# A change to a kernel

A Trainium2 kernel in raw Bass. Each change is traced through the code before it is run; then its result is given, and at the end why.

## The inputs

From the reference program:

~~~python
D_MODEL = 1024
BATCH = 1
SEQ = 1024
DEPTH = 2
DEC_BATCH = 8
DEC_SEQ = 1
PAST_LEN = 1024
PAGE_SIZE = 128
MIX_W = D_MODEL
POOL_W = MIX_W // 2
POOL_WINDOWS = (2, 4, 8, 16)
POOL_GROUPS = len(POOL_WINDOWS)
POOL_GC = POOL_W // POOL_GROUPS
POOL_HIST = max(POOL_WINDOWS) - 1
ATTN_W = MIX_W - POOL_W
HEAD_DIM = 64
VDIM = 2 * HEAD_DIM
N_HEADS = ATTN_W // VDIM
IN_W = POOL_W + 3 * ATTN_W
D_FF = 2816
CONV_W = 3
ROPE_THETA = 10000.0
Q_BLOCK = 128
EPS = 1e-6
kernel_name = "hymba_pool_diffattn_convffn_step"
F32 = jnp.float32
_drawn_inputs = setup_inputs
def setup_inputs(seed: int = 0) -> dict:
    key = jax.random.key(seed)
    ks = jax.random.split(key, 24)
    n = lambda i, shape: jax.random.normal(ks[i], shape, F32)
    n_pages = PAST_LEN // PAGE_SIZE
    n_used = DEC_BATCH * n_pages
    n_pool = n_used + max(1, n_used // 4)
    page_table = jax.random.permutation(ks[0], n_pool)[:n_used].reshape(DEC_BATCH, n_pages).astype(jnp.int32)
    return {
        "x_prompt": n(1, (BATCH, SEQ, D_MODEL)),
        "x_sample": n(2, (DEC_BATCH, DEC_SEQ, D_MODEL)),
        "cache_k": n(3, (DEPTH, n_pool, PAGE_SIZE, N_HEADS, VDIM)),
        "cache_v": n(4, (DEPTH, n_pool, PAGE_SIZE, N_HEADS, VDIM)),
        "state_pool": n(5, (DEPTH, DEC_BATCH, POOL_HIST, POOL_W)),
        "state_conv": n(6, (DEPTH, DEC_BATCH, CONV_W - 1, D_FF)),
        "page_table": page_table,
        "norm1_g": 1.0 + 0.02 * n(7, (DEPTH, D_MODEL)),
        "w_in": n(8, (DEPTH, D_MODEL, IN_W)) * D_MODEL ** -0.5,
        "pool_w": n(9, (DEPTH, POOL_GROUPS, POOL_GC, POOL_GC)) * POOL_GC ** -0.5,
        "pool_scale": 1.0 + 0.1 * n(10, (DEPTH, POOL_W)),
        "lam_q1": 0.1 * n(11, (DEPTH, HEAD_DIM)),
        "lam_k1": 0.1 * n(12, (DEPTH, HEAD_DIM)),
        "lam_q2": 0.1 * n(13, (DEPTH, HEAD_DIM)),
        "lam_k2": 0.1 * n(14, (DEPTH, HEAD_DIM)),
        "subln_g": 1.0 + 0.02 * n(15, (DEPTH, VDIM)),
        "w_out": n(16, (DEPTH, MIX_W, D_MODEL)) * MIX_W ** -0.5,
        "norm2_g": 1.0 + 0.02 * n(17, (DEPTH, D_MODEL)),
        "w_up": n(18, (DEPTH, D_MODEL, 2 * D_FF)) * D_MODEL ** -0.5,
        "conv_w": n(19, (DEPTH, CONV_W, D_FF)) * CONV_W ** -0.5,
        "conv_b": 0.01 * n(20, (DEPTH, D_FF)),
        "w_down": n(21, (DEPTH, D_FF, D_MODEL)) * D_FF ** -0.5,
        "final_g": 1.0 + 0.02 * n(22, (D_MODEL,)),
    }
def setup_inputs(seed=0):
    import zlib
    import numpy as np
    out = dict(_drawn_inputs(seed))
    spreads = {}
    factors = {'subln_g': 4.849, 'conv_b': 21.941, 'final_g': 8.065, 'norm2_g': 2.806}
    for name, (base, spread) in spreads.items():
        noise = np.random.default_rng([zlib.crc32(name.encode()), seed]).standard_normal(out[name].shape)
        drawn = base * np.exp(spread * noise) if base else spread * noise
        out[name] = __import__('jax').numpy.asarray(drawn.astype(out[name].dtype))
    for name, factor in factors.items():
        out[name] = (out[name] * factor).astype(out[name].dtype)
    return out
~~~

## The kernel

This version passes the check below. Parts that the changes do not touch are left out, as marked.

~~~python
import math
from contextlib import ExitStack
import numpy as np
import concourse.bass as bass
from concourse import mybir
F32 = mybir.dt.float32
F32R = mybir.dt.float32r
I32 = mybir.dt.int32
BF16 = mybir.dt.bfloat16
ALU = mybir.AluOpType
ACT = mybir.ActivationFunctionType
AX_X = mybir.AxisListType.X
P = 128
D_MODEL, SEQ, DEPTH, DEC_BATCH = 1024, 1024, 2, 8
PAST_LEN, PAGE_SIZE = 1024, 128
N_PAGES = PAST_LEN // PAGE_SIZE
RUN = 8
GROUPS = PAGE_SIZE // RUN
assert GROUPS * N_PAGES == P and RUN == N_PAGES
POOL_W, POOL_WINDOWS, POOL_HIST = 512, (2, 4, 8, 16), 15
N_HEADS, HEAD_DIM = 4, 64
VDIM = 2 * HEAD_DIM
# ... lines 23 to 26 left out
T = SEQ + DEC_BATCH
NT = 3
TW = T // NT
KC = D_MODEL // P
FC = D_FF // P
QT_N = SEQ // P
# ... lines 33 to 37 left out
ORDER = [7, 0, 6, 1, 5, 2, 4, 3]
SOFTMAX_STEP = 1
WEIGHTS_STEP = 3
VALUES_AT = {4: (0, 1), 5: (2, 3), 6: (4, 5), 7: (6, 7)}
def rounds(i):
    return [list(range(a, min(a + 4, i + 1))) for a in range(0, i + 1, 4)]
def head_uses():
    g, t = [("u",), ("q",), ("k",), ("qb", 0), ("qb", 1), ("y",), ("v",)], ["state", "uout"]
    t += [("k", 0), ("k", 1), "small"]
    g += [("wg", m) for m in range(KC)]
    t += [("v", 0), ("v", 1)]
    g += [("s", 0, 0), ("s", 0, 1)]
# ... lines 50 to 57 stand in the diff
        if s == SOFTMAX_STEP:
            g.append(("soft",))
    t += [("o", QT_N - 1), ("o", QT_N)]
    g += [("wh", m) for m in range(KC)]
    return {k: n for n, k in enumerate(g)}, {k: n for n, k in enumerate(t)}
HG, HT = head_uses()
G_HEAD, T_HEAD, O_HEAD = len(HG), len(HT), QT_N + 1
assert G_HEAD % 2 == 0
G_SETUP = 10
G_FFN = 2 + KC
G0_HEADS = 1
G0_NORM2 = G0_HEADS + G_HEAD * N_HEADS
G0_A0 = G0_NORM2 + 1
G0_FFN = G0_A0 + 1
G_LAYER = G0_FFN + G_FFN * (FC - 1) + G_FFN - 1
assert G_LAYER % 2 == 0
# ... lines 74 to 78 left out
SAMPLES = QT_N - 1
def out_rows(n):
    return (SEQ, DEC_BATCH) if n == SAMPLES else (ORDER[min(n, QT_N - 1)] * P, P)
CON = {}
for _name, _width in (("ident", P), ("ones", P), ("causal", P), ("delta", 64), ("rowsel", 8), ("sign", 2),
# ... lines 84 to 93 left out
PAR_W = sum(n for _, n in PAR.values())
# ... lines 95 to 103 left out
    put("rowsel", np.tile(np.eye(8), (2, 1)), slice(0, 16))
# ... lines 105 to 124 left out
def hybrid_decoder_kernel(nc, x_prompt, x_sample, cache_k, cache_v, state_pool, state_conv, page_table, norm1_g, w_in,
# ... lines 126 to 129 left out
    with ExitStack() as ctx:
        def sb(name, shape, dt=F32):
            return ctx.enter_context(nc.sbuf_tensor(name, shape, dt))
        def sem(name):
            return ctx.enter_context(nc.semaphore(name))
# ... lines 135 to 161 left out
        lam = sb("lam", [P, 16])
# ... lines 163 to 167 left out
        bank = ctx.enter_context(nc.psum_tensor("bank", [P, 8, 512], F32))
        t_bank = bank[:, 6, :]
        o_bank = bank[:, 7, :]
        p_bank = bank[:, 2, :]
        s_bank = bank[:, 5, :]
        table_in, rope_in, params_in, lam_in_s, pages_in = sem("table_in"), sem("rope_in"), sem("params_in"), sem("lam_landed"), sem("pages_in")
        x_in = [sem(f"x_in{i}") for i in range(QT_N + 1)]
        w_in_s = [sem(f"w_landed{i}") for i in range(SLOTS)]
        page_in = [sem(f"page_landed{i}") for i in range(4)]
        pw_in, sp_in, sc_in = sem("pool_w_landed"), sem("state_pool_landed"), sem("state_conv_landed")
        k_out_s, v_out_s, small_out, u_out_s = sem("k_stored"), sem("v_stored"), sem("small_stored"), sem("u_stored")
        conv_out_s, pool_copy, y_out = sem("conv_stored"), sem("pool_copied"), sem("y_stored")
        g_full, g_free = [sem("group0_full"), sem("group1_full")], [sem("group0_free"), sem("group1_free")]
        t_full, t_free = sem("tbank_full"), sem("tbank_free")
        p_full, p_free = sem("pbank_full"), sem("pbank_free")
        o_full, o_free = sem("obank_full"), sem("obank_free")
        w_hi_done, w_lo_done = sem("w_hi_done"), sem("w_lo_done")
        sq_done, acc_done, y_done, hi_done = sem("sq_done"), sem("acc_done"), sem("y_done"), sem("act_hi_done")
        lo_pool, lo_dve = sem("act_lo_pool"), sem("act_lo_dve")
        pool_d, roped, diag_done = sem("pool_d_done"), sem("roped"), sem("diag_done")
        y_hi_done, k_mul, k_red = sem("pool_y_hi_done"), sem("k_multiplied"), sem("k_reduced")
        att_bias, att_a, att_sq, mix_hi_done = sem("att_bias"), sem("att_weights"), sem("att_squares"), sem("mix_hi_done")
# ... lines 190 to 195 stand in the diff
        dve_step, act_step, lam_sum, lam_exp = sem("dve_step"), sem("act_step"), sem("lam_sum"), sem("lam_exp")
        def c_(name, rows=slice(None)):
            a, w = CON[name]
            return con[rows, a:a + w]
        def sl(n, width):
            return slice(n, n + width) if isinstance(n, int) else bass.ds(n, width)
        def c_at(name, n, width=1, rows=slice(None)):
            a, _ = CON[name]
# ... lines 204 to 207 left out
        ident, ones = c_("ident"), c_("ones")
# ... lines 209 to 216 left out
        def grp(p):
            return bank[:, 3 * p:3 * p + 3, :]
        def grp3(p):
            return bank[:, 3 * p:3 * p + 3, 0:TW]
        def tiles(ap):
            return ap.rearrange("p (a b) -> p a b", a=NT)
# ... lines 223 to 229 left out
        spread = rot[:, 0:512].rearrange("p (j b a) -> p j b a", j=N_PAGES, b=8)
# ... lines 231 to 236 left out
        soft = bq[0:16, 0:1025]
# ... lines 238 to 241 left out
        sel8, diag8 = small[0:16, 24:32], small[0:16, 32:40]
        soft_m, soft_nb, soft_l, soft_cf = (small[0:16, 40:41], small[0:16, 41:42], small[0:16, 42:43],
# ... lines 244 to 258 left out
        def full(eng, u):
            eng.wait_ge(g_full[u[0]], u[1] + 1)
        def released(eng, u):
            eng.wait_ge(g_free[u[0]], u[1] + 2)
# ... lines 263 to 271 left out
        def _(sp):
# ... lines 273 to 278 left out
            for j in range(N_PAGES):
                sp.dma_start(pages[j * GROUPS:(j + 1) * GROUPS, :],
                             page_table[j:j + 1, :].broadcast_to([GROUPS, DEC_BATCH])).then_inc(pages_in, 16)
# ... lines 282 to 292 left out
            for n, v in enumerate((lam_q1, lam_k1, lam_q2, lam_k2)):
                src = v.rearrange("l d -> (l d)").rearrange("(a n) -> a n", a=1).broadcast_to([P, DEPTH * HEAD_DIM])
# ... lines 295 to 444 left out
        def _(act):
# ... lines 446 to 467 left out
            with act.Fori(0, DEPTH) as l:
# ... lines 469 to 471 left out
                with act.Fori(0, N_HEADS) as h:
                    it = l * N_HEADS + h
                    ug = lambda name: use_head(l, h, name)
                    ta = lambda name: t_head(l, h, name)
# ... lines 476 to 494 left out
                    act.wait_ge(t_full, ta("uout") + 1)
                    act.wait_ge(u_out_s, it * 32)
                    act.activation(u_out[:, :], t_bank[0:POOL_HIST, 0:P], ACT.Copy).then_inc(act_step, 1)
                    act.activation(us_out[:, :], t_bank[0:8, P:2 * P], ACT.Copy).then_inc(t_free, 1)
                    act.wait_ge(t_free, ta("uout") + 2)
                    act.dma_start(pool_new_prompt[l, 0, :, bass.ds(h * P, P)], u_out[:, :]).then_inc(u_out_s, 16)
# ... lines 501 to 504 left out
                    for n in range(2):
                        full(act, ug(("qb", n)))
                        act.activation(bq[:, n * 512:(n + 1) * 512], grp(ug(("qb", n))[0])[:, 0, :], ACT.Copy
                                       ).then_inc(g_free[ug(("qb", n))[0]], 1)
                    hi(5, ug(("k",)))
                    full(act, ug(("y",)))
                    act.activation(tiles(mix_hi[:, :]), grp3(ug(("y",))[0]), ACT.Copy,
                                   scale=p_at("pool_scale", l, h)).then_inc(y_hi_done, 1)
                    full(act, ug(("v",)))
                    act.wait_ge(roped, it * 2 + 2)
                    act.activation(rot[:, T:T + 8], grp(ug(("v",))[0])[:, NT - 1, TW - 8:TW], ACT.Copy
                                   ).then_inc(act_step, 1)
                    act.activation(tiles(v_T), grp3(ug(("v",))[0]), ACT.Copy).then_inc(g_free[ug(("v",))[0]], 1)
                    act.wait_ge(v_out_s, it * 16)
                    for r in range(2):
                        act.wait_ge(t_full, ta(("k", r)) + 1)
                        act.activation(k_tok[:, 4 * r:4 * r + 4, :], t_bank.rearrange("p (a b) -> p a b", a=4), ACT.Copy
                                       ).then_inc(t_free, 1)
                    act.wait_ge(t_free, ta(("k", 1)) + 2)
                    act.dma_start(k_new_prompt[l, 0, :, :, h, :].rearrange("t p d -> p t d"), k_tok[:, :, :]
                                  ).then_inc(k_out_s, 16)
                    act.wait_ge(t_full, ta("small") + 1)
                    act.wait_ge(small_out, it * 32)
                    act.activation(ks_out[:, :], t_bank[0:8, 0:P], ACT.Copy).then_inc(act_step, 1)
                    act.activation(v_dup[:, :], t_bank[0:16, P:2 * P], ACT.Copy).then_inc(t_free, 1)
                    act.wait_ge(t_free, ta("small") + 2)
# ... lines 531 to 534 left out
                    for r in range(2):
                        act.wait_ge(t_full, ta(("v", r)) + 1)
                        act.activation(v_tok[:, 4 * r:4 * r + 4, :], t_bank.rearrange("p (a b) -> p a b", a=4), ACT.Copy
                                       ).then_inc(t_free, 1)
                    act.wait_ge(t_free, ta(("v", 1)) + 2)
# ... lines 540 to 542 left out
                    def exps(s):
                        width = (ORDER[s] + 1) * P
                        for c in range(2):
                            act.wait_ge(att_bias, it * 2 * QT_N + 2 * s + c + 1)
                            p = ug(("s", s, c))[0]
                            src = bank[:, 3 * p:3 * p + 2, :].rearrange("p a b -> p (a b)")[:, 0:width]
                            act.activation(probs[s % 2][:, c, 0:width], src, ACT.Exp,
                                           bias=stat[:, s % 2, 2 + c:3 + c], scale=HEAD_DIM ** -0.5,
                                           accum_out=stat[:, s % 2, 4 + c:5 + c]).then_inc(g_free[p], 1)
                    def squares(s):
                        rows = out_rows(s)[1]
                        act.wait_ge(o_full, it * O_HEAD + s + 1)
                        src = s_bank if s == SAMPLES else o_bank
                        if s != SAMPLES:
                            act.wait_ge(inv_done, it * QT_N + min(s, QT_N - 1) + 1)
                        act.activation(junk[0:rows, s % 2, :], src[0:rows, 0:P], ACT.Square, scale=inv_sum(s),
                                       accum_out=stat[0:rows, s % 2, 6:7]).then_inc(att_sq, 1)
                    def mix(s):
                        at, n = out_rows(s)
                        act.wait_ge(t_full, ta(("o", s)) + 1)
                        act.activation(mix_hi[:, at:at + n], t_bank[:, 0:n], ACT.Copy, scale=sub_gain
                                       ).then_inc(mix_hi_done, 1)
                    exps(0)
                    for s in range(QT_N):
# ... lines 567 to 570 left out
                        for r, blocks in enumerate(rounds(ORDER[s])):
                            if r == 0:
                                act.wait_ge(p_full, it * QT_N + s + 1)
                                act.activation(a_T[:, 0, 0:P * len(blocks)], p_bank[:, 0:P * len(blocks)], ACT.Copy
                                               ).then_inc(p_free, 1)
                            else:
                                act.wait_ge(t_full, ta(("p", s)) + 1)
                                act.activation(a_T[:, 1, 0:P * len(blocks)], t_bank[:, 0:P * len(blocks)], ACT.Copy
                                               ).then_inc(t_free, 1)
# ... lines 580 to 593 stand in the diff
                    mix(QT_N - 1)
                    mix(QT_N)
                norm(l * 2 + 1, use_layer(l, G0_NORM2 - 1), l * T_LAYER + T0_NORM2)
                def evacuate_a(c, u):
                    full(act, u)
                    act.wait_ge(t_full, t_ffn(l, c, 0) + 1)
                    act.wait_ge(conv_done, l * FC + c)
                    rows = ext[:, 1026:1050].rearrange("p (b j) -> p b j", b=8)
                    act.activation(rows[:, :, 0:2], t_bank[:, 0:16].rearrange("p (b j) -> p b j", b=8), ACT.Copy
                                   ).then_inc(t_free, 1)
                    g = grp(u[0])
                    act.activation(ext[:, 2:2 + 2 * TW].rearrange("p (a b) -> p a b", a=2), g[:, 0:2, 0:TW], ACT.Copy
                                   ).then_inc(act_step, 1)
                    act.activation(ext[:, 2 + 2 * TW:2 + SEQ], g[:, 2, 0:TW - 8], ACT.Copy).then_inc(act_step, 1)
                    act.activation(rows[:, :, 2], g[:, 2, TW - 8:TW], ACT.Copy).then_inc(g_free[u[0]], 1)
                    released(act, u)
                    act.activation(conv_c[:, :], ext[:, 2:1050], ACT.Identity, bias=p_at("conv_b", l, c),
                                   scale=p_at("conv_w", l, c + 2 * FC)).then_inc(taps0, 1)
                def silu(c):
                    act.wait_ge(conv_done, l * FC + c + 1)
                    act.wait_ge(g_lo_done, l * FC + c)
                    act.activation(gate[:, 0:SEQ], conv_c[:, 0:SEQ], ACT.Silu).then_inc(act_step, 1)
                    act.activation(gate[:, SEQ:T], conv_c[:, 1026:1048:3], ACT.Silu).then_inc(silu_done, 1)
                def store_conv(c):
                    act.wait_ge(t_full, t_ffn(l, c, 1) + 1)
                    act.wait_ge(conv_out_s, (l * FC + c) * 48)
                    act.activation(conv_out[:, :], t_bank[0:26, 0:P], ACT.Copy).then_inc(t_free, 1)
                    act.wait_ge(t_free, t_ffn(l, c, 1) + 2)
# ... lines 622 to 626 left out
                def gate_hi(c, u):
                    released(act, u)
                    act.activation(mix_hi[:, :], gate[:, :], ACT.Copy).then_inc(g_hi_done, 1)
# ... lines 630 to 642 left out
            last = DEPTH * (G_LAYER // 2)
# ... lines 644 to 651 left out
            for t in range(1, QT_N + 1, 2):
                u = use(G_SETUP // 2 + last, t)
                full(act, u)
                src = bank[:, 3 * u[0]:3 * u[0] + 2, :].rearrange("p a b -> p (a b)")
                act.activation(x_buf(t), src, ACT.Copy, scale=rs[:, t:t + 1]).then_inc(g_free[u[0]], 1)
# ... lines 657 to 662 left out
        def _(pe):
            def wait_free(u):
                pe.wait_ge(g_free[u[0]], u[1] + 1)
            def wait_t(seq):
                pe.wait_ge(t_free, seq + 1)
            def unit_ready(n):
                pe.wait_ge(w_lo_done, n + (1 + W_CREDIT))
            def up_unit(n, slot, u, norm_index=None):
# ... lines 671 to 673 left out
                for k in range(KC):
                    for n_, (w, x) in enumerate(((w_hi, act_hi), (w_lo, act_hi), (w_hi, act_lo))):
# ... lines 676 to 679 left out
                        for t in range(NT):
                            ins = pe.matmul(g[:, t, 0:TW], w[:, slot, k * P:(k + 1) * P],
# ... lines 682 to 684 left out
            def down_part(slot, m, u, tiles_=range(NT), first=True, last=True):
                if first:
                    wait_free(u)
                g = grp(u[0])
                for n_, (w, x) in enumerate(((w_hi, mix_hi), (w_hi, mix_lo), (w_lo, mix_hi))):
                    for t in tiles_:
                        ins = pe.matmul(g[:, t, 0:TW], w[:, slot, m * P:(m + 1) * P], x[:, t * TW:(t + 1) * TW],
                                        start=(n_ == 0), stop=(n_ == 2))
                if last:
                    ins.then_inc(g_full[u[0]], 1)
# ... lines 695 to 699 left out
            for t in range(QT_N + 1):
# ... lines 701 to 705 left out
                for k in range(KC):
                    ins = pe.transpose(g[:, k * P:k * P + rows], x_buf(t)[0:rows, k * P:(k + 1) * P],
# ... lines 708 to 712 left out
            for l in range(DEPTH):
                ins = pe.transpose(bank[:, 3 * u[0], l * P:l * P + PAR_W], k_tok[0:PAR_W, l, :],
                                   ident[0:PAR_W, 0:PAR_W])
            ins.then_inc(g_full[u[0]], 1)
            def token_sums(ni, t_use):
                wait_t(t_use)
                pe.wait_ge(acc_done, (ni + 1) * (KC - 1))
                for t in range(QT_N + 1):
                    rows = P if t < QT_N else 8
                    ins = pe.matmul(t_bank[0:rows, t:t + 1], rot[:, t * P:t * P + rows], ones[:, 0:1], start=True,
                                    stop=True)
                ins.then_inc(t_full, 1)
            def norm_sum(ni, u, t_use):
# ... lines 726 to 729 left out
                for t in range(NT):
                    ins = pe.matmul(g[:, t, 0:TW], ones, bq[:, t * TW:(t + 1) * TW], start=True, stop=True)
                ins.then_inc(g_full[u[0]], 1)
            with pe.Fori(0, DEPTH) as l:
                norm_sum(l * 2, use_layer(l, 0), l * T_LAYER)
                with pe.Fori(0, N_HEADS) as h:
# ... lines 736 to 738 left out
                    ta = lambda name: t_head(l, h, name)
                    pe.wait_ge(sp_in, (it + 1) * 16)
                    wait_t(ta("state"))
                    pe.transpose(t_bank[:, 0:120], state_in[:, :], ident[0:120, 0:120]).then_inc(t_full, 1)
# ... lines 743 to 745 left out
                    wait_t(ta("uout"))
                    pe.transpose(t_bank[0:POOL_HIST, 0:P], ue[:, SEQ:SEQ + POOL_HIST], ident)
                    pe.transpose(t_bank[0:8, P:2 * P], u_hist[:, :, POOL_HIST], ident).then_inc(t_full, 1)
# ... lines 749 to 759 left out
                    for t in range(NT):
                        ins = pe.matmul(grp(u[0])[:, t, 0:TW], pw[:, :], pool_dd[:, t * TW:(t + 1) * TW],
                                        start=True, stop=True)
                    ins.then_inc(g_full[u[0]], 1)
                    up_unit(n0 + 3, 0, ug(("v",)))
                    def turn(name, r, src):
                        wait_t(ta((name, r)))
                        for a in range(4):
                            i = 4 * r + a
                            ins = pe.transpose(t_bank[:, a * P:(a + 1) * P], src[:, i * P:(i + 1) * P], ident)
                        ins.then_inc(t_full, 1)
# ... lines 771 to 774 left out
                    for m in range(KC):
# ... lines 776 to 778 left out
                        if m == 1:
                            wait_t(ta("small"))
                            released(pe, ug(("v",)))
                            pe.transpose(t_bank[0:8, 0:P], kT[:, SEQ:T], ident)
                            pe.transpose(t_bank[0:16, P:2 * P], rot[:, SEQ:T + 8], ident).then_inc(t_full, 1)
                    def scores(s):
                        i = ORDER[s]
                        width = (i + 1) * P
                        for c in range(2):
                            u = ug(("s", s, c))
                            wait_free(u)
                            rows = slice(c * HEAD_DIM, (c + 1) * HEAD_DIM)
                            for n, at in enumerate(range(0, i * P, 512)):
                                w = min(512, i * P - at)
                                pe.matmul(bank[:, 3 * u[0] + n, 0:w], qT[rows, i * P:(i + 1) * P],
                                          kT[rows, at:at + w], start=True, stop=True)
                            last = bank[:, 3 * u[0] + i // 4, (i % 4) * P:(i % 4 + 1) * P]
                            pe.matmul(last, qT[rows, i * P:(i + 1) * P], kT[rows, i * P:(i + 1) * P],
                                      start=True, stop=False)
                            ins = pe.matmul(last, mask[:, 0, :], mask[:, 1, :], start=False, stop=True)
                            ins.then_inc(g_full[u[0]], 1)
                    def values(b):
                        page_landed(pe, it, DEC_BATCH + b)
                        for t in range(RUN):
                            ins = pe.matmul(s_bank[0:8, 0:P], spread[:, t, b, :], page[:, b % 4, t, :],
                                            start=(b == 0 and t == 0), stop=False)
                        ins.then_inc(v_used, 1)
                    def weigh(s):
                        i = ORDER[s]
                        rr = rounds(i)
                        pe.wait_ge(att_a, it * QT_N + s + 1)
                        for r, blocks in enumerate(rr):
                            to = (p_bank, t_bank)[r]
                            if r == 0:
                                pe.wait_ge(p_free, it * QT_N + s)
                            else:
                                wait_t(ta(("p", s)))
                            for n, b in enumerate(blocks):
                                ins = pe.transpose(to[:, n * P:(n + 1) * P], probs[s % 2][:, 0, b * P:(b + 1) * P],
# ... lines 818 to 824 stand in the diff
                            pe.matmul(s_bank[0:8, 0:P], diag8, v_dup[:, :], start=False, stop=True
                                      ).then_inc(o_full, 1)
                        pe.wait_ge(o_free, it * O_HEAD + s + 1)
                        if s == 0:
                            pe.wait_ge(t_free, ta(("v", 1)) + 2)
                        for r, blocks in enumerate(rr):
                            if r == 0:
                                pe.wait_ge(p_free, it * QT_N + s + 1)
                            else:
                                pe.wait_ge(t_free, ta(("p", s)) + 2)
                            for n, b in enumerate(blocks):
                                ins = pe.matmul(o_bank[:, 0:P], a_T[:, r, n * P:(n + 1) * P],
                                                v_tok[:, b, :], start=(b == 0), stop=(b == i))
                        ins.then_inc(o_full, 1)
                    def turn_out(s):
                        rows = out_rows(s)[1]
                        pe.wait_ge(o_free, it * O_HEAD + s + 2)
                        wait_t(ta(("o", s)))
                        pe.matmul(t_bank[:, 0:rows], o_norm[0:rows, s % 2, :], ident[0:rows, 0:rows], start=True,
                                  stop=True).then_inc(t_full, 1)
                    scores(0)
                    turn("v", 0, v_T)
                    turn("v", 1, v_T)
# ... lines 848 to 863 stand in the diff
                            pe.wait_ge(k_red, (it + 1) * DEC_BATCH)
                            for j in range(N_PAGES):
                                pe.transpose(bank[0:16, 3 * u[0] + j // 4, (j % 4) * P:(j % 4 + 1) * P],
                                             s_score[:, :, :, j], ident)
                            pe.matmul(bank[0:16, 3 * u[0] + 2, 0:1], comp8, ones[:, 0:1], start=True, stop=True
                                      ).then_inc(g_full[u[0]], 1)
                    turn_out(QT_N - 1)
# ... lines 871 to 882 stand in the diff
                f0 = l * U_LAYER + U_FFN0
                def state_rows(c):
                    pe.wait_ge(sc_in, (l * FC + c + 1) * 16)
                    wait_t(t_ffn(l, c, 0))
                    pe.matmul(t_bank[:, 0:16], state_in[0:16, :], ident[0:16, 0:16], start=True, stop=True
                              ).then_inc(t_full, 1)
                def new_rows(c):
                    pe.wait_ge(taps0, l * FC + c + 1)
                    wait_t(t_ffn(l, c, 1))
                    pe.transpose(t_bank[0:26, 0:P], ext_tail, ident).then_inc(t_full, 1)
# ... lines 893 to 908 left out
            for t in range(QT_N + 1):
# ... lines 910 to 912 left out
                g = bank[:, 3 * u[0]:3 * u[0] + 2, :].rearrange("p a b -> p (a b)")
                for k in range(KC):
                    ins = pe.transpose(g[0:rows, k * P:(k + 1) * P], resid[:, k, t * P:t * P + rows], ident)
                ins.then_inc(g_full[u[0]], 1)
        @block.vector
        def _(dve):
            class Chain:
                def __init__(self, base):
                    self.base, self.n = base, 0
                def __call__(self, ins):
# ... lines 923 to 929 stand in the diff
            dve.memset(small[:, 2:3], 0.0).then_inc(t_free, 1)
            dve.memset(small[:, 3:4], 0.0).then_inc(o_free, 1)
            dve.memset(small[:, 5:6], 0.0).then_inc(v_used, V_CREDIT)
            dve.memset(small[:, 6:7], 0.0).then_inc(y_hi_done, 1)
            for t in range(QT_N + 1):
                u = use(0, t)
                full(dve, u)
                rows = P if t < QT_N else 8
                g = bank[:, 3 * u[0]:3 * u[0] + 2, :].rearrange("p a b -> p (a b)").rearrange("p (k r) -> p k r", k=KC)
                dve.tensor_copy(resid[:, :, t * P:t * P + rows], g[:, :, 0:rows]).then_inc(g_free[u[0]], 1)
# ... lines 940 to 943 left out
            step(dve.tensor_copy(mask[:, 1, :], c_("causal")))
            dve.wait_ge(pages_in, 16 * N_PAGES)
            page_f, idx_f = small[:, 8:16], small[:, 16:24]
            step(dve.tensor_copy(page_f, pages[:, :]))
            step(dve.tensor_scalar(idx_f, page_f, float(GROUPS), None, ALU.mult))
            step(dve.tensor_scalar(idx_f, idx_f, c_("group"), None, ALU.add))
# ... lines 950 to 954 left out
            for n in range(2):
                step(dve.tensor_tensor(lam_in[:, 2 * n, :], lam_in[:, 2 * n, :], lam_in[:, 2 * n + 1, :], ALU.mult))
            step(dve.tensor_reduce(lam[:, 0:2], lam_in[:, 0, :].rearrange("p (l d) -> p l d", l=DEPTH), AX_X, ALU.add))
            dve.tensor_reduce(lam[:, 2:4], lam_in[:, 2, :].rearrange("p (l d) -> p l d", l=DEPTH), AX_X, ALU.add
                              ).then_inc(lam_sum, 1)
            dve.wait_ge(lam_exp, 1)
            step(dve.tensor_tensor(lam[:, 0:2], lam[:, 4:6], lam[:, 6:8], ALU.subtract))
            step(dve.tensor_tensor(lam[:, 0:2], lam[:, 0:2], c_("lam_init"), ALU.add))
            for l in range(DEPTH):
                step(dve.scalar_tensor_tensor(out=lam[0:16, 8 + l:9 + l], in0=c_("sign", slice(0, 16))[:, 1:2],
                                              scalar=lam[0:16, l:l + 1], in1=c_("sign", slice(0, 16))[:, 0:1],
# ... lines 966 to 970 left out
            for l in range(DEPTH):
# ... lines 972 to 978 left out
                ins = dve.tensor_scalar(par[:, l, a:a + 1], par[:, l, a:a + 1], con[:, one + l:one + l + 1],
# ... lines 980 to 982 left out
            ins.then_inc(g_free[u[0]], 1)
# ... lines 984 to 986 left out
            def norm_squares(ni):
                for k in range(1, KC):
                    dve.wait_ge(sq_done, ni * KC + k + 1)
                    if k == 1:
                        dve.scalar_tensor_tensor(out=rot[:, 0:T], in0=rot[:, 0:T], scalar=D_MODEL * EPS / P,
                                                 in1=sq_ring[1], op0=ALU.add, op1=ALU.add).then_inc(acc_done, 1)
                    else:
                        dve.wait_ge(acc_done, ni * (KC - 1) + k - 1)
                        dve.tensor_tensor(rot[:, 0:T], rot[:, 0:T], sq_ring[k % 2], ALU.add).then_inc(acc_done, 1)
# ... lines 996 to 1005 left out
            def norm(ni, u, gains):
                norm_scale(ni, u)
                for k in range(KC + 1):
                    if k < KC:
# ... lines 1010 to 1012 left out
                        dve.scalar_tensor_tensor(out=tiles(sq_ring[k % 3]), in0=tiles(resid[:, k, :]), scalar=gains(k),
                                                 in1=grp3(u[0]), op0=ALU.mult, op1=ALU.mult).then_inc(y_done, 1)
# ... lines 1015 to 1027 left out
            with dve.Fori(0, DEPTH) as l:
                norm(l * 2, use_layer(l, 0), lambda k: p_at("norm1_g", l, k))
                with dve.Fori(0, N_HEADS) as h:
                    it = l * N_HEADS + h
                    ug = lambda name: use_head(l, h, name)
                    ta = lambda name: t_head(l, h, name)
# ... lines 1034 to 1038 left out
                    src, dst = ue, pool_a
                    for k in range(4):
# ... lines 1041 to 1044 left out
                        src, dst = dst, (pool_b if k % 2 == 0 else pool_a)
# ... lines 1046 to 1050 left out
                    dve.scalar_tensor_tensor(out=pool_dd[:, SEQ:T], in0=pool_b[:, 1039 + 15:1167:16],
                                             scalar=c_at("poolinv", h), in1=ue[:, 1039 + 15:1167:16],
                                             op0=ALU.mult, op1=ALU.subtract).then_inc(pool_d, 1)
                    def rope(n, name, dst):
# ... lines 1055 to 1060 left out
                        dve.tensor_tensor(dst[:, :], dst[:, :], c_("cos"), ALU.mult).then_inc(dve_step, 1)
                        dve.tensor_tensor(rot[:, 0:T], rot[:, 0:T], c_("sin"), ALU.mult).then_inc(dve_step, 1)
                        step.n += 2
                        dve.wait_ge(dve_step, step.base + step.n)
                        dve.tensor_tensor(dst[:, :], dst[:, :], rot[:, 0:T], ALU.add).then_inc(roped, 1)
# ... lines 1066 to 1077 left out
                    def k_sum(b):
                        dve.wait_ge(k_mul, it * DEC_BATCH + b + 1)
                        src = page[:, b % 4, :, :].rearrange("p j (c d) -> p j c d", c=2)
# ... lines 1081 to 1084 left out
                    dve.scalar_tensor_tensor(out=tiles(mix_lo[:, :]), in0=grp3(u[0]), scalar=p_at("pool_scale", l, h),
                                             in1=tiles(mix_hi[:, :].bitcast(F32)), op0=ALU.mult, op1=ALU.subtract
                                             ).then_inc(g_free[u[0]], 1)
# ... lines 1088 to 1093 left out
                    def maxima(s):
                        width = (ORDER[s] + 1) * P
                        for c in range(2):
                            u = ug(("s", s, c))
                            full(dve, u)
                            src = bank[:, 3 * u[0]:3 * u[0] + 2, :].rearrange("p a b -> p (a b)")[:, 0:width]
                            step(dve.tensor_reduce(stat[:, s % 2, c:c + 1], src, AX_X, ALU.max))
                            dve.tensor_scalar(stat[:, s % 2, 2 + c:3 + c], stat[:, s % 2, c:c + 1],
                                              -(HEAD_DIM ** -0.5), None, ALU.mult).then_inc(att_bias, 1)
                    def combine(s):
                        width = (ORDER[s] + 1) * P
                        released(dve, ug(("s", s, 0)))
                        released(dve, ug(("s", s, 1)))
                        st = stat[:, s % 2, :]
                        step(dve.reciprocal(st[:, 5:6], st[:, 5:6]))
                        step(dve.scalar_tensor_tensor(out=st[:, 5:6], in0=st[:, 5:6], scalar=neg_lam, in1=st[:, 4:5],
                                                      op0=ALU.mult, op1=ALU.mult))
                        pr = probs[s % 2]
                        dve.scalar_tensor_tensor(out=pr[:, 0, 0:width], in0=pr[:, 1, 0:width], scalar=st[:, 5:6],
                                                 in1=pr[:, 0, 0:width], op0=ALU.mult, op1=ALU.add).then_inc(att_a, 1)
                        dve.reciprocal(st[:, 7:8], st[:, 4:5]).then_inc(inv_done, 1)
                    def normalise(s):
                        rows = out_rows(s)[1]
                        dve.wait_ge(att_rms, it * O_HEAD + s + 1)
                        ss = stat[0:rows, s % 2, 6:7]
                        src = s_bank if s == SAMPLES else o_bank
                        dve.tensor_scalar(o_norm[0:rows, s % 2, :], src[0:rows, 0:P], ss, inv_sum(s), ALU.mult, ALU.mult
                                          ).then_inc(o_free, 1)
                    def mix(s):
                        at, n = out_rows(s)
                        dve.wait_ge(mix_hi_done, it * O_HEAD + s + 1)
                        dve.scalar_tensor_tensor(out=mix_lo[:, at:at + n], in0=t_bank[:, 0:n],
                                                 scalar=sub_gain, in1=mix_hi[:, at:at + n].bitcast(F32),
                                                 op0=ALU.mult, op1=ALU.subtract).then_inc(t_free, 1)
                    maxima(0)
                    k_sum(6)
                    k_sum(7)
# ... lines 1131 to 1161 stand in the diff
                    mix(QT_N - 1)
                    mix(QT_N)
                    add_rows(lambda m: ug(("wh", m)))
                    assert step.n == STEP_HEAD, step.n
                norm(l * 2 + 1, use_layer(l, G0_NORM2), lambda k: p_at("norm2_g", l, k))
                fstep = l * STEP_LAYER + (N_HEADS * STEP_HEAD + 1 + base0)
                def taps(c):
                    dve.wait_ge(taps0, l * FC + c + 1)
                    dve.scalar_tensor_tensor(out=conv_c[:, :], in0=ext[:, 1:1049], scalar=p_at("conv_w", l, c + FC),
                                             in1=conv_c[:, :], op0=ALU.mult, op1=ALU.add).then_inc(dve_step, 1)
                    dve.wait_ge(dve_step, fstep + c + 1)
                    dve.scalar_tensor_tensor(out=conv_c[:, :], in0=ext[:, 0:1048], scalar=p_at("conv_w", l, c),
                                             in1=conv_c[:, :], op0=ALU.mult, op1=ALU.add).then_inc(conv_done, 1)
                def gate_b(c, u):
                    full(dve, u)
                    dve.wait_ge(silu_done, l * FC + c + 1)
                    dve.tensor_tensor(tiles(gate[:, :]), grp3(u[0]), tiles(gate[:, :]), ALU.mult
                                      ).then_inc(g_free[u[0]], 1)
# ... lines 1180 to 1194 left out
            for k in range(KC):
                dve.tensor_scalar(resid[:, k, :], resid[:, k, :], p_at("final_g", 0, k), None, ALU.mult
                                  ).then_inc(y_done, 1)
            dve.wait_ge(norm_rs, 2 * DEPTH + 1)
            for t in range(0, QT_N + 1, 2):
# ... lines 1200 to 1202 left out
                src = bank[0:rows, 3 * u[0]:3 * u[0] + 2, :].rearrange("p a b -> p (a b)")
                dve.tensor_scalar(x_buf(t)[0:rows, :], src, rs[0:rows, t:t + 1], None, ALU.mult
                                  ).then_inc(g_free[u[0]], 1)
# ... lines 1206 to 1234 left out
~~~

## The check

Each version is built for the chip and then run in the instruction-level simulator with its race detector on. The run must end, and the outputs must be finite and agree with the reference within bounds. A version can fail by a data race, a semaphore race, a deadlock, NaN or inf, wrong values, a read of memory that it has not written, or a refusal by the build. The simulator fills memory that was never written with NaN and refuses most reads of bytes that still belong to an earlier tile.

## Change 1, to the kernel above

~~~diff
--- before.py
+++ after.py
@@ -50,8 +50,6 @@
     for s in range(QT_N):
         if s + 1 < QT_N:
             g += [("s", s + 1, 0), ("s", s + 1, 1)]
-        if s == WEIGHTS_STEP:
-            t.append("soft")
         t += [("p", s)] * (len(rounds(ORDER[s])) - 1)
         if s >= 1:
             t.append(("o", s - 1))
@@ -190,6 +188,8 @@
         inv_done = sem("inv_sum_done")
         idx_ready, idx_step = sem("idx_ready"), sem("idx_step")
         att_rms, pool_step, norm_diag, norm_rs = sem("att_rms"), sem("pool_step"), sem("norm_diag"), sem("norm_rs")
+        weights_full, spread_done = sem("sample_weights_full"), sem("sample_weights_spread")
+        soft_exp = sem("soft_exp_done")
         soft_bias, soft_sel, v_used = sem("soft_bias"), sem("soft_sel"), sem("v_used")
         taps0, conv_done, silu_done, g_hi_done, g_lo_done = (sem("tap2_done"), sem("conv_done"), sem("silu_done"),
                                                              sem("gate_hi_done"), sem("gate_lo_done"))
@@ -580,14 +580,18 @@
                         if s + 1 < QT_N:
                             exps(s + 1)
                         if s == SOFTMAX_STEP:
+                            u = ug(("soft",))
+                            full(act, u)
+                            p = u[0]
+                            act.activation(soft[:, 0:PAST_LEN],
+                                           bank[0:16, 3 * p:3 * p + 2, :].rearrange("p a b -> p (a b)"), ACT.Copy
+                                           ).then_inc(act_step, 1)
+                            act.activation(soft[:, PAST_LEN:PAST_LEN + 1], bank[0:16, 3 * p + 2, 0:1], ACT.Copy
+                                           ).then_inc(g_free[p], 1)
+                        if s == SOFTMAX_STEP + 1:
                             act.wait_ge(soft_bias, it + 1)
-                            p = ug(("soft",))[0]
-                            act.activation(soft[:, 0:PAST_LEN],
-                                           bank[0:16, 3 * p:3 * p + 2, :].rearrange("p a b -> p (a b)"), ACT.Exp,
-                                           bias=soft_nb, scale=HEAD_DIM ** -0.5, accum_out=soft_l
-                                           ).then_inc(act_step, 1)
-                            act.activation(soft[:, PAST_LEN:PAST_LEN + 1], bank[0:16, 3 * p + 2, 0:1], ACT.Exp,
-                                           bias=soft_nb, scale=HEAD_DIM ** -0.5).then_inc(g_free[p], 1)
+                            act.activation(soft[:, 0:PAST_LEN + 1], soft[:, 0:PAST_LEN + 1], ACT.Exp, bias=soft_nb,
+                                           scale=HEAD_DIM ** -0.5, accum_out=soft_l).then_inc(soft_exp, 1)
                     squares(QT_N - 1)
                     mix(QT_N - 2)
                     squares(QT_N)
@@ -818,7 +822,7 @@
                                                    ident)
                             ins.then_inc((p_full, t_full)[r], 1)
                         if s == min(VALUES_AT):
-                            pe.wait_ge(t_free, ta("soft") + 2)
+                            pe.wait_ge(spread_done, it + 1)
                         for b in VALUES_AT.get(s, ()):
                             values(b)
                         if s == max(VALUES_AT):
@@ -848,16 +852,15 @@
                     for s in range(QT_N):
                         if s + 1 < QT_N:
                             scores(s + 1)
-                        if s == WEIGHTS_STEP:
-                            pe.wait_ge(soft_sel, it + 1)
-                            wait_t(ta("soft"))
-                            for j in range(N_PAGES):
-                                ins = pe.matmul(t_bank[:, j * 8:j * 8 + 8], soft[:, j * P:(j + 1) * P], sel8,
-                                                start=True, stop=True)
-                            ins.then_inc(t_full, 1)
                         weigh(s)
                         if s >= 1:
                             turn_out(s - 1)
+                        if s == WEIGHTS_STEP:
+                            pe.wait_ge(soft_sel, it + 1)
+                            for j in range(N_PAGES):
+                                ins = pe.matmul(s_bank[:, j * 8:j * 8 + 8], soft[:, j * P:(j + 1) * P], sel8,
+                                                start=True, stop=True)
+                            ins.then_inc(weights_full, 1)
                         if s == SOFTMAX_STEP:
                             u = ug(("soft",))
                             wait_free(u)
@@ -871,12 +874,14 @@
                     turn_out(QT_N)
                     unit_ready(n0 + 5)
                     pe.wait_ge(t_free, ta(("o", QT_N - 1)) + 2)
-                    assert ORDER[-1] * P >= TW and (ORDER[-1] + 1) * P <= 2 * TW
+                    late = ORDER[-1] * P // TW
+                    assert late == ((ORDER[-1] + 1) * P - 1) // TW
+                    early = [t for t in range(NT) if t != late]
                     for m in range(2):
-                        down_part(2, m, ug(("wh", m)), (0, 2), last=False)
+                        down_part(2, m, ug(("wh", m)), early, last=False)
                     pe.wait_ge(t_free, ta(("o", QT_N)) + 2)
                     for m in range(2):
-                        down_part(2, m, ug(("wh", m)), (1,), first=False)
+                        down_part(2, m, ug(("wh", m)), (late,), first=False)
                     for m in range(2, KC):
                         down_part(2, m, ug(("wh", m)))
                 norm_sum(l * 2 + 1, use_layer(l, G0_NORM2), l * T_LAYER + T0_NORM2)
@@ -923,7 +928,7 @@
                     self.n += 1
                     ins.then_inc(dve_step, 1)
                     dve.wait_ge(dve_step, self.base + self.n)
-            STEP_SETUP, STEP_HEAD, STEP_FFN = 26, 62, 1
+            STEP_SETUP, STEP_HEAD, STEP_FFN = 26, 60, 1
             STEP_LAYER = STEP_HEAD * N_HEADS + 1 + STEP_FFN * FC
             for p in range(2):
                 dve.memset(small[:, p:p + 1], 0.0).then_inc(g_free[p], 1)
@@ -1131,31 +1136,27 @@
                     for s in range(QT_N):
                         if s >= 2:
                             mix(s - 2)
-                        if s == WEIGHTS_STEP:
-                            dve.wait_ge(t_full, ta("soft") + 1)
-                            w = t_bank[:, 0:64].rearrange("p (j b a) -> p j b a", j=8, a=1).broadcast_to([P, 8, 8, 8])
-                            d = c_("delta").rearrange("p (o b a) -> p o b a", o=1, b=8).broadcast_to([P, 8, 8, 8])
-                            dve.tensor_tensor(spread[:, :, :, :], w, d, ALU.mult).then_inc(t_free, 1)
                         combine(s)
+                        if s >= 1:
+                            normalise(s - 1)
                         if s + 1 < QT_N:
                             maxima(s + 1)
-                        if s >= 1:
-                            normalise(s - 1)
-                        if s == SOFTMAX_STEP:
-                            u = ug(("soft",))
-                            full(dve, u)
-                            src = bank[0:16, 3 * u[0]:3 * u[0] + 2, :].rearrange("p a b -> p (a b)")
-                            step(dve.tensor_reduce(soft_m, src, AX_X, ALU.max))
-                            step(dve.tensor_tensor(soft_m, bank[0:16, 3 * u[0] + 2, 0:1], soft_m, ALU.max))
+                        if s == SOFTMAX_STEP + 1:
+                            released(dve, ug(("soft",)))
+                            step(dve.tensor_reduce(soft_m, soft[:, 0:PAST_LEN + 1], AX_X, ALU.max))
                             dve.tensor_scalar(soft_nb, soft_m, -(HEAD_DIM ** -0.5), None, ALU.mult
                                               ).then_inc(soft_bias, 1)
-                            released(dve, u)
-                            own = soft[:, PAST_LEN:PAST_LEN + 1]
-                            step(dve.tensor_tensor(soft_l, soft_l, own, ALU.add))
+                        if s == WEIGHTS_STEP:
+                            dve.wait_ge(soft_exp, it + 1)
                             step(dve.reciprocal(soft_l, soft_l))
                             step(dve.tensor_tensor(soft_cf, soft_l, lam[0:16, bass.ds(l + 8, 1)], ALU.mult))
                             step(dve.tensor_scalar(sel8, c_("rowsel", slice(0, 16)), soft_cf, None, ALU.mult))
-                            dve.tensor_scalar(diag8, sel8, own, None, ALU.mult).then_inc(soft_sel, 1)
+                            dve.tensor_scalar(diag8, sel8, soft[:, PAST_LEN:PAST_LEN + 1], None, ALU.mult
+                                              ).then_inc(soft_sel, 1)
+                            dve.wait_ge(weights_full, it + 1)
+                            w = s_bank[:, 0:64].rearrange("p (j b a) -> p j b a", j=8, a=1).broadcast_to([P, 8, 8, 8])
+                            d = c_("delta").rearrange("p (o b a) -> p o b a", o=1, b=8).broadcast_to([P, 8, 8, 8])
+                            dve.tensor_tensor(spread[:, :, :, :], w, d, ALU.mult).then_inc(spread_done, 1)
                     normalise(QT_N - 1)
                     mix(QT_N - 2)
                     normalise(QT_N)
~~~

### Trace

1. Hunks in order.
- `head_uses`: the t-bank use "soft" goes, so `T_HEAD` falls by 1. The group use `("soft",)` stays.
- New semaphores `weights_full`, `spread_done`, `soft_exp`.
- ACT: at s=1 raw copies of the sample scores from PSUM into `soft` (part of `bq`). At s=2 one in-place Exp over 1025 columns with `accum_out=soft_l`.
- PE `weigh`: the wait before `values` becomes `spread_done`.
- PE loop: the weights matmuls move after `weigh(3)` and `turn_out(2)`, from `t_bank` (bank 6) to `s_bank` (bank 5).
- PE tail: tile lists `early`/`late`.
- `STEP_HEAD` 62 to 60.
- DVE loop: `normalise(s-1)` before `maxima(s+1)`; the softmax is split over s=2 and s=3, and the spread follows `weights_full`.

2. t-bank counts. Are PE's t uses still in list order? From the list: s=0 gives p0; s=1 gives o0; s=2 gives p2, o1; s=3 has one round, so only o2; s=4 gives p4, o3. PE at step 3 runs `weigh(3)` (no t use), then `turn_out(2)`. One `t_full` and one `t_free` increment per head leave together, and `T_HEAD = len(HT)` follows. How `t_head` and `T0_NORM2` are formed is left out; the printed names derive from the table.

3. Group of "soft". Indices: 7 uses, then 8 wg (7..14), s0 at 15,16, s1 at 17,18, s2 at 19,20, soft 21, s3 at 22,23. With `G0_HEADS = 1` and even `G_HEAD` (7+8+2+14+1+8 = 40), soft falls in the even group, banks 0..2. Its column in bank 2 shares `p_bank`. Could `weigh(2)` overwrite it before ACT's copy? `scores(3)` comes first on PE, and (s,3,1) is the next even use, so its `wait_free(u)` needs the `g_free[p]` increment of the second copy. ScalarE's queue is strict FIFO by the Trainium skill's PSUM page, which is about queue order; is the 1024-column copy also finished? The evacuation copies elsewhere release a group with a last copy in the same way, for example the first two `ext` copies, which increment only `act_step`, before the third increments `g_free`. The old pair of Exps had the same shape and readers after it, so the new data path brings no new kind of assumption, although completion is not stated more strongly than FIFO.

4. `soft` lies in `bq`, which holds the broadcast q. Could the earlier raw copy overwrite q while it is still multiplied? `full(act, u)` needs PE's last soft matmul, issued after `pe.wait_ge(k_red, (it + 1) * DEC_BATCH)`; each reduction follows `dve.wait_ge(k_mul, it * DEC_BATCH + b + 1)`. All eight products are therefore done.

5. Softmax chain. DVE at s=2: `released(dve, ug(("soft",)))`, reduce over all 1025 columns (1024 plus 1, both written), then `soft_nb` with `soft_bias`. ACT waits `soft_bias`, so its in-place Exp follows both its own copies and DVE's read. `accum_out` covers the own column, which the old code added separately, and the maximum covers it too. DVE at s=3 waits `soft_exp` to it+1 before `reciprocal(soft_l)`. `diag8` reads exponentiated column 1024. Values are algebraically equal.

6. Next head: `soft_nb` is rewritten after DVE had waited for the preceding Exp through `soft_exp`; `soft_l` is rewritten by ACT only after a new `soft_bias`, behind DVE's stepped read. Each new semaphore has one increment per head and a threshold of it+1.

7. Bank 5. Who else holds it at step 3? Scores reach at most 1024 columns: `bank[:, 3 * u[0] + n, ...]`, n = 0 or 1, so banks 3 and 4. `exps` and `maxima` read two banks. soft is in group 0. The last whole-group user in group 1 is wg 7 (index 14, odd), and (s,0,1) (index 16, shifted 17, odd) waits for that group's release. The preceding head's `squares(7)` and `normalise(7)` finish ahead of its `turn_out(7)` through `o_free`. Bank 5 is idle.

8. Matmuls into it: 8 writes of [128, 8], K=16, all `start=True`, disjoint columns, nothing to accumulate. TensorE matmuls complete in program order, so the last one's `weights_full` covers all eight. DVE reads 64 columns; PE's `values(0)` waits `spread_done` to it+1, then its `start=True` clears the bits of the bank's quadrant and later matmuls accumulate over columns 0:128. No PE write meets DVE's read, and stale weights are overwritten.

9. Does `spread` (rot 0:512) lose a reader guard? The removed `t_full` wait is replaced by `weights_full`, later in PE order. PE's transpose of `rot[:, SEQ:T + 8]` uses other columns.

10. Deadlock, step 1. DVE combine(1), normalise(0), maxima(2). normalise(0) needs `squares(0)` and then `att_rms`, whose producer is left out; `squares` needs `o_full` of `weigh(0)` only. ACT exps(2) frees (s,2,0); PE runs weigh(1), turn_out(0), soft; ACT `full(soft)` opens.
Step 2: scores(3) gets the group, maxima(3) runs, exps(3), then `soft_bias`, then Exp.
Step 3: DVE combine(3), normalise(2), maxima(4), `soft_exp` (already in ACT's step 2), `soft_sel`, then blocks on `weights_full`. PE needs scores(4) (freed by exps(3)), weigh(3) (`att_a`, a_T copy, `o_free` from normalise(2)) and turn_out(2) (t_free from DVE mix(1)). All were issued before DVE's block. Step 4 has `spread_done` set ahead of combine(4).
Middle and last trips, s=5 and s=7: normalise(s-1) waits on weigh(s-1), independent of maxima(s+1).

11. Reordered normalise. `maxima(s+1)` writes stat columns 0..3 of slot (s-1)%2; normalise reads 6 and 7 there. `o_norm[(s-1)%2]` was last read by turn_out(s-3), behind `mix(s-2)` at the top of the step. No clash.

12. Step counts: old softmax steps 6 (reduce, max, add, reciprocal, two scalings), new 4 (reduce, reciprocal, two scalings). 62 - 2 = 60, which meets the assert. `act_step` keeps one increment in this block.

13. Tail: TW = 344; 384//344 = 1 and 511//344 = 1; `late` = 1, `early` = [0, 2], same tiles as before. Sample columns 1024..1031 are in tile 2, covered by the first wait.

14. Operands: ACT reading PSUM into SBUF, DVE with one PSUM input, PE output of one bank: all legal. No deciding fault was found. The riskiest new access is the weights in bank 5 beside `values`, closed by `pe.wait_ge(spread_done, it + 1)`. The forecast is a pass, with residual doubt in the omitted `att_rms` and index helper lines.

Verdict before the run: it passes the check (chance of passing: 91 in 100).

### Result

The version passed the check.

## Why change 1 passed

A near version deadlocked:

~~~text
DeadlockException: Deadlock detected!
simulate(): machine quiescent with 43 timeline(s) still parked — deadlock:
  core 0 I-1195: parked on SemWait { wait: SyncWait { sync_type: semaphore, id: 137, ant_name: Some("pbank_full"), wait_mode: sem_ge_reg, wait_value: None, wait_reg: Some("Activation_tmp_1192") }, receive_overhead_ns: 8 }
  core 0 I-2434: parked on SemWait { wait: SyncWait { sync_type: semaphore, id: 136, ant_name: Some("tbank_free"), wait_mode: sem_ge_reg, wait_value: None, wait_reg: Some("PE_tmp_2431") }, receive_overhead_ns: 29 }
[cut]
~~~

From that version to this one:

~~~diff
--- before.py
+++ after.py
@@ -54,6 +54,4 @@
         if s >= 1:
             t.append(("o", s - 1))
-        if s == WEIGHTS_STEP:
-            t.append("soft")
         if s == SOFTMAX_STEP:
             g.append(("soft",))
@@ -191,4 +189,5 @@
         idx_ready, idx_step = sem("idx_ready"), sem("idx_step")
         att_rms, pool_step, norm_diag, norm_rs = sem("att_rms"), sem("pool_step"), sem("norm_diag"), sem("norm_rs")
+        weights_full, spread_done = sem("sample_weights_full"), sem("sample_weights_spread")
         soft_exp = sem("soft_exp_done")
         soft_bias, soft_sel, v_used = sem("soft_bias"), sem("soft_sel"), sem("v_used")
@@ -824,5 +823,5 @@
                             ins.then_inc((p_full, t_full)[r], 1)
                         if s == min(VALUES_AT):
-                            pe.wait_ge(t_free, ta("soft") + 2)
+                            pe.wait_ge(spread_done, it + 1)
                         for b in VALUES_AT.get(s, ()):
                             values(b)
@@ -859,9 +858,8 @@
                         if s == WEIGHTS_STEP:
                             pe.wait_ge(soft_sel, it + 1)
-                            wait_t(ta("soft"))
                             for j in range(N_PAGES):
-                                ins = pe.matmul(t_bank[:, j * 8:j * 8 + 8], soft[:, j * P:(j + 1) * P], sel8,
+                                ins = pe.matmul(s_bank[:, j * 8:j * 8 + 8], soft[:, j * P:(j + 1) * P], sel8,
                                                 start=True, stop=True)
-                            ins.then_inc(t_full, 1)
+                            ins.then_inc(weights_full, 1)
                         if s == SOFTMAX_STEP:
                             u = ug(("soft",))
@@ -1156,8 +1154,8 @@
                             dve.tensor_scalar(diag8, sel8, soft[:, PAST_LEN:PAST_LEN + 1], None, ALU.mult
                                               ).then_inc(soft_sel, 1)
-                            dve.wait_ge(t_full, ta("soft") + 1)
-                            w = t_bank[:, 0:64].rearrange("p (j b a) -> p j b a", j=8, a=1).broadcast_to([P, 8, 8, 8])
+                            dve.wait_ge(weights_full, it + 1)
+                            w = s_bank[:, 0:64].rearrange("p (j b a) -> p j b a", j=8, a=1).broadcast_to([P, 8, 8, 8])
                             d = c_("delta").rearrange("p (o b a) -> p o b a", o=1, b=8).broadcast_to([P, 8, 8, 8])
-                            dve.tensor_tensor(spread[:, :, :, :], w, d, ALU.mult).then_inc(t_free, 1)
+                            dve.tensor_tensor(spread[:, :, :, :], w, d, ALU.mult).then_inc(spread_done, 1)
                     normalise(QT_N - 1)
                     mix(QT_N - 2)
~~~

The weak place is DVE's stop inside step 3: it issues `dve.wait_ge(weights_full, it + 1)` before `mix(2)`, which stands only at the top of step 4. PE must therefore reach the weights matmuls without anything that `mix(2)` releases. It does: `weigh(3)` needs `normalise(2)`, `turn_out(2)` needs the t-bank release of `mix(1)`, and DVE has issued both by then. The matmuls write `s_bank`, which is free, and wait only for `soft_sel`.

The near version put the same matmuls into `t_bank` behind `wait_t(ta("soft"))`, with "soft" listed straight after `("o", 2)`. That wait needs the release of o2, whose `t_free` increment is in DVE's `mix(2)`. DVE stood at `dve.wait_ge(t_full, ta("soft") + 1)`, before `mix(2)`, so PE and DVE waited on each other. The message fits: I-2434 is parked on `tbank_free` with `PE_tmp_2431`, likely this wait. I-1195, on `pbank_full`, is likely ScalarE waiting for `weigh(4)`. The DVE entry is not in the printed part.

The rule comes from the code: a wait on an in-order queue must not need an increment that stands behind another engine's wait for its result. `weights_full` and `spread_done` take the transfer out of the t-bank order.

The trace in hindsight. The forecast was right. Step 10 decided it, by listing what PE needs before DVE's block: `normalise(2)` and `mix(1)`, both issued earlier. It did not say that `mix(2)` comes after the block, which is why the shared bank deadlocked. Step 10 is false in "`squares` needs `o_full` of `weigh(0)` only": it also waits for `inv_done` from `combine(0)`, which DVE issues before `normalise(0)`. Step 7 is false in "index 14, odd": 14 is even, and the shifted index 15 is odd.

`att_rms` and the index helpers rested on left-out lines; the passing run settles both doubts for the simulator. Step 3's completion of the 1024-column copy rested partly on an analogy; the run settles it there, not on the chip.

To carry over. When a transfer between two engines is moved within a loop whose bank is handed round in a fixed order, find who releases the preceding use and check that this release is issued before the consumer blocks on the transfer.
